# A change to a kernel

A Trainium2 kernel in raw Bass. Each change is traced through the code before it is run; then its result is given, and at the end why.

## The inputs

From the reference program:

~~~python
D_MODEL = 1024
BATCH = 1
SEQ = 256
DEPTH = 2
N_MIXERS = 2
N_CONV_LAYERS = (DEPTH + 1) // 2
N_ATTN_LAYERS = DEPTH // 2
N_HEADS = 16
HEAD_DIM = D_MODEL // N_HEADS
MOBA_BLOCK = 256
MOBA_TOP_K = 3
Q_CHUNK = 64
CONV_WIDTH = 31
D_FF = 4 * D_MODEL
N_MOD = 6
EPS = 1e-6
GRID_W = 64
CTX_LEN = 256
CHUNK = 128
A_WIDTH = 2 * D_MODEL
A_GROUPS = 8
A_GW = A_WIDTH // A_GROUPS
HEAD_DIM_2 = 64
N_HEADS_2 = D_MODEL // HEAD_DIM_2
N_KV_HEADS = N_HEADS_2 // 4
GQA_GROUP = N_HEADS_2 // N_KV_HEADS
B_WIDTH = N_HEADS_2 * HEAD_DIM_2
KV_WIDTH = N_KV_HEADS * HEAD_DIM_2
WINDOW = 128
ATT_BLOCK = 128
BAND = ATT_BLOCK + 2 * WINDOW
ROPE_AXIS_DIM = HEAD_DIM_2 // 2
ROPE_BASE = 10000.0
LN_EPS = 1e-5
NEG_INF = -1e30
_drawn_inputs = setup_inputs
def setup_inputs(seed=0):
    out = dict(first_inputs(seed))
    for name, value in second_inputs(seed + 1).items():
        if name != "x":
            out[name + "_2"] = value
    return out
def setup_inputs(seed=0):
    import zlib
    import numpy as np
    out = dict(_drawn_inputs(seed))
    spreads = {}
    factors = {'conv_b_in': 8.0,
     'conv_dw_b': 7.645,
     'conv_ln_b': 8.0,
     'conv_b_out': 8.0,
     'attn_q_norm_g': 8.0,
     'attn_k_norm_g': 6.382,
     'ctx_2': 8.0,
     'c_ctx_2': 4.108,
     'ada_b_2': 8.0,
     'ln_b_2': 4.027,
     'a_ln_g_2': 8.0,
     'a_ln_b_2': 8.0,
     'a_b_s_2': 8.0,
     'b_w_in_2': 2.703,
     'b_sink_2': 64.0,
     'b_w_out_2': 2.768}
    for name, (base, spread) in spreads.items():
        noise = np.random.default_rng([zlib.crc32(name.encode()), seed]).standard_normal(out[name].shape)
        drawn = base * np.exp(spread * noise) if base else spread * noise
        out[name] = __import__('jax').numpy.asarray(drawn.astype(out[name].dtype))
    for name, factor in factors.items():
        out[name] = (out[name] * factor).astype(out[name].dtype)
    return out
~~~

## The kernel

This version passes the check below. Parts that the changes do not touch are left out, as marked.

~~~python
import math
from contextlib import ExitStack
import numpy as np
import concourse.bass as bass
from concourse import mybir
P = 128
D = 1024
KT = D // P
T = 256
UC = 256
UNIT = KT * UC
RING = 4
SPLITS = 2
PAIRS = 3
# ... lines 15 to 36 left out
UNITS = []
for j in range(4):
    UNITS += [("conv_a", j), ("conv_g", j)]
CONV_OUT = len(UNITS)
# ... lines 41 to 57 left out
MIX_B = len(UNITS)
# ... lines 59 to 62 left out
NW = len(UNITS)
# ... lines 64 to 171 left out
RS_PAIR = {1: (CONV_OUT + 1) % PAIRS, 5: (MIX_B + 1) % PAIRS, 7: (NW + 1) % PAIRS}
# ... lines 173 to 185 left out
CONST = {}
# ... lines 187 to 199 left out
def build(nc, stream, first_in, cols_in, cond_in, const_in, x_in, ctx_in, ws_in, bs_in, out):
    with ExitStack() as ctx:
        def sb(name, shape, dt=F32):
            return ctx.enter_context(nc.sbuf_tensor(name, shape, dt))
        def sem(name):
            return ctx.enter_context(nc.semaphore(name))
# ... lines 206 to 213 left out
        HT = sb("HT", [P, KT * T])
# ... lines 215 to 236 left out
        token_rs = sb("token_rs", [P, 2])
        token_d = sb("token_d", [P, 2, 2])
        sm = sb("sm", [P, 3, 12])
        prod = ctx.enter_context(nc.psum_tensor("prod", [P, PAIRS, 1024], F32))
        misc = ctx.enter_context(nc.psum_tensor("misc", [P, 2, 512], F32))
# ... lines 242 to 247 left out
        first_mu, rest = rows[:, 0, :], rows[:, 1, :]
# ... lines 249 to 252 left out
        ones = con[:, CONST["ones"]:CONST["ones"] + P]
# ... lines 254 to 280 left out
        ROPED = [(Q[:, 2 * j:2 * j + 2, :], Q_hi[:, 2 * j:2 * j + 2, :], Q_lo[:, 2 * j:2 * j + 2, :])
# ... lines 282 to 285 left out
        H = HT[:, :].rearrange("p (k t) -> p k t", k=KT)
# ... lines 287 to 343 left out
        centred = sem("centred")
# ... lines 345 to 355 left out
        var_prep = sem("var_prep")
# ... lines 357 to 431 left out
        def pair(w):
            return prod[:, w % PAIRS, :]
        def conv_bank(j):
            if j == 3:
                return tiles(CONV_OUT - 1, T)
            bank = prod[:, 2, 0:2 * T] if j == 2 else misc[:, j, :]
# ... lines 438 to 447 left out
        def value_bank(c, t):
            if c % 2:
                return prod[:, 1, 512 * t:512 * (t + 1)] if t < 2 else misc[:, t - 2, :]
            return prod[:, 2 if t < 2 else 0, 512 * (t % 2):512 * (t % 2 + 1)]
# ... lines 452 to 454 left out
        def score_pair(p):
            return prod[:, 0 if p % 2 else 2, :]
# ... lines 457 to 460 left out
        def _(sp):
# ... lines 462 to 507 left out
            for k in range(0, KT, 2):
                sp.wait_ge(h_final, k + 2)
                sp.dma_start(out[:, k:k + 2, :], H[:, k:k + 2, :]).then_inc(out_stored, 16)
            sp.wait_ge(out_stored, 16 * (KT // 2))
        @block.scalar
        def _(act):
# ... lines 514 to 521 left out
            def squares(n, src, dst, ready, tiles_=range(KT)):
                for k in tiles_:
                    ready(k)
                    A(dst[:, k, :], src[:, k, :], ACT.Square).then_inc(sq_ready, 1)
            def rstd(n):
                _, var, rs, _ = stat_rows(n)
                if n in BY_TOKEN:
                    var = rs = token_rs[:, :]
                if n not in (2, 3, 4) and n not in FIRST_MEAN:
                    nc.scalar.preload_act_table(ACT.Sqrt)
                act.wait_ge(var_prep, VAR_DONE[n])
                A(rs, var, ACT.Sqrt).then_inc(rstd_ready, 1)
            def square_pairs(n, src, which):
                for k in which:
                    act.wait_ge(centred, 8 * LN_INDEX[n] + k + 2)
                    A(H[:, k:k + 2, :], src[:, k:k + 2, :], ACT.Square).then_inc(sq_ready, 2)
            def biased_hi(n, s, bias, src=H, c=0, first=None, which=range(KT)):
                first = 8 * n if first is None else first
                for k in which:
                    act.wait_ge(h_scaled, first + k + 1)
                    A(XH[:, k, c:c + T], src[:, k, :], ACT.Identity, bias=bias(k))\
                        .then_inc(acts_hi, 1)
            def modulated_hi(m, src, c, which):
                for k in which:
                    A(XH[:, k, c:c + T], src[:, k, :], ACT.Identity, bias=mod2[:, 0, m, k:k + 1],
# ... lines 547 to 584 left out
            def drain(w):
# ... lines 586 to 605 left out
                elif kind == "conv_out":
                    j = u[1]
                    act.wait_ge(mod_step, MOD_DONE[2])
                    if j < 2:
                        act.wait_ge(drained["dve"], DRAINED[CONV_OUT - 1][1])
# ... lines 611 to 631 left out
                elif kind in ("q", "k"):
                    j = u[1]
                    dst, sq = (Q, H) if kind == "q" else (K1, C)
# ... lines 635 to 681 left out
                if n in (2, 3, 4):
                    squares(n, X, H, lambda k: act.wait_ge(x_updated, LAST_XU[n] + k + 1),
# ... lines 684 to 693 left out
            def attention_1(a, b):
                for p in range(a, b):
                    if 5 <= p < KT + 5:
                        k = p - 5
                        act.wait_ge(alibi_out, k + 1)
                        A(XH[:, k, 0:T], misc[:, k % 2, 0:T], ACT.Copy).then_inc(acts_hi, 1)
# ... lines 700 to 709 left out
                    if 2 <= p < KT + 2:
                        h = p - 2
                        act.wait_ge(alibi_turned, 2 * h + 1)
                        A(PT1[0][:, h % 2, :], prod[:, 1, 0:3 * P], ACT.Copy).then_inc(alibi_copied_act, 1)
# ... lines 714 to 717 left out
            def roped_tiles_hi(a, b):
                for n in range(a, b):
                    src, hi, _ = ROPED[n]
                    act.wait_ge(roped, 3 * (n + 1))
                    A(hi, src, ACT.Copy).then_inc(roped_hi, 1)
            def copy_turned(h):
                for off in range(2):
                    act.wait_ge(pair_turned, 2 * h + off + 1)
                    A(PT2[:, off, h % 2, :], prod[:, 1, 512 * off:512 * (off + 1)], ACT.Copy)\
                        .then_inc(pair_copied, 1)
            def attention_2(a, b):
                for p in range(a, b):
                    if p == 2:
                        roped_tiles_hi(4, 5)
                    if p >= 6 and p % 2 == 0:
                        k = (p - 6) // 2
                        act.wait_ge(o_gated, k + 1)
                        A(XH[:, k, 0:T], H[:, k, :], ACT.Copy).then_inc(acts_hi, 1)
# ... lines 736 to 748 left out
            def boundary(n):
# ... lines 750 to 754 left out
                elif n == CONV_OUT:
                    nc.scalar.preload_act_table(ACT.Sqrt)
                    square_pairs(1, CV, (0, 2, 4))
                    squares(1, CV, H, lambda k: act.wait_ge(centred, k + 1), (6, 7))
                    rstd(1)
                    for k in range(KT + 1):
                        if k < KT:
                            act.wait_ge(h_scaled, 8 + k + 1)
                            A(TS[:, k, :], H[:, k, :], ACT.Silu, bias=cl("conv_ln_b", k))\
# ... lines 764 to 769 left out
                elif n == MIX_A:
                    act.wait_ge(row_sums, 1)
                    act.wait_ge(f_lo, 32)
                    A(RSB, misc[:, :, :].rearrange("p a (b c) -> p (a b) c", c=P), ACT.Copy)\
# ... lines 774 to 776 left out
                elif n == MIX_B:
                    squares(5, X, H, lambda k: act.wait_ge(x_updated, XU_A + 28 + k - 5), (6, 7))
                    rstd(5)
                    biased_hi(5, 8, lambda k: shift3[:, 0, k:k + 1], H, 0, 56)
# ... lines 781 to 791 left out
            squares(0, X, H, lambda k: None)
            rstd(0)
            nc.scalar.preload_act_table(ACT.Sigmoid)
            for q in range(4):
                act.wait_ge(h_scaled, 2 * q + 2)
                act.wait_ge(mod_step, 3 * (q + 1))
                for k in (2 * q, 2 * q + 1):
                    A(H[:, k, :], H[:, k, :], ACT.Identity, bias=mod1[:, 0, k:k + 1],
                      scale=mod1[:, 1, k:k + 1]).then_inc(h_ready, 1)
                act.wait_ge(h_ready, 2 * q + 2)
                A(XH[:, 2 * q:2 * q + 2, 0:T], H[:, 2 * q:2 * q + 2, :], ACT.Copy).then_inc(acts_hi, 2)
            split_hi(FIRST_UNITS)
            for s in range(FIRST_UNITS, NW + 2):
# ... lines 805 to 814 left out
                if s == CONV_OUT + 1:
                    shift_copies(3, (1, 2))
                    split_hi(CONV_OUT)
                    shift_copies(3, (3,))
                    conv_copy(1)
                if s == MIX_B:
                    act.wait_ge(groups_summed, 1)
                    A(groups_5, misc[:, 0, T:2 * T], ACT.Copy, scale=1.0 / CHANS).then_inc(groups_copied, 1)
                if FIRST_UNITS < s < NW and s not in AHEAD and s not in BEHIND and s != CONV_OUT:
                    split_hi(s)
                if s in (MIX_B + 2, MIX_B + 4):
                    c = T if s == MIX_B + 2 else 0
                    act.wait_ge(groups_summed, 2 if s == MIX_B + 2 else 3)
                    A(groups_6, misc[:, 1, c:c + T], ACT.Copy, scale=1.0 / CHANS).then_inc(groups_copied, 1)
# ... lines 829 to 878 left out
            squares(7, X, H, lambda k: act.wait_ge(x_updated, XU_B + k + 1), (6, 7))
            rstd(7)
            for k in range(KT):
                act.wait_ge(h_scaled, 72 + k + 1)
                A(H[:, k, :], H[:, k, :], ACT.Identity, bias=cl("ln_b_2", 8 + k)).then_inc(h_final, 1)
# ... lines 884 to 916 left out
        def _(dve):
            vec = nc.vector
            stt, ts, tt = vec.scalar_tensor_tensor, vec.tensor_scalar, vec.tensor_tensor
# ... lines 920 to 937 left out
            def dots(n, pieces=(0, 1)):
# ... lines 939 to 944 left out
                for i in pieces:
                    k = 2 * quarter + i
                    w = places[PLACE[n]][:, i * D:(i + 1) * D]
                    if block_no == 2:
                        vec.tensor_tensor_reduce(scrap, w, cond[:, 0, :], 1.0, 0.0, ALU.mult, ALU.add,
                                                 got[:, 0, k:k + 1]).then_inc(dot_done, 1)
                        dve.wait_ge(dot_done, count_dots())
                        ins = vec.tensor_tensor_reduce(w, w, cond[:, 1, :], 1.0, 0.0, ALU.mult, ALU.add,
                                                       got[:, 1, k:k + 1])
                    else:
                        ins = vec.tensor_tensor_reduce(w, w, cond[:, 0, :], 1.0, 0.0, ALU.mult, ALU.add,
# ... lines 956 to 966 left out
            def first_dots(part, q):
                i = FIRST_CHUNKS.index((part, q))
                for k in (2 * q, 2 * q + 1):
# ... lines 970 to 972 left out
                    ins = vec.tensor_tensor_reduce(w, w, cond[:, 0, :], 1.0, 0.0, ALU.mult, ALU.add,
# ... lines 974 to 978 left out
                if part == 1:
                    step(stt(out=m, in0=dot[:, 1, 0, 2 * q:2 * q + 2], scalar=1.0, in1=b, op0=ALU.add, op1=ALU.add))
                    dve.wait_ge(mod_step, count["mod"])
                    step(tt(m, m, cl("mix_g", 2 * q, 2), ALU.mult))
                else:
                    step(tt(m, dot[:, 0, 0, 2 * q:2 * q + 2], b, ALU.add))
            def add_first_squares():
                dve.wait_ge(sq_ready, KT)
                tt(H[:, 0:4, :], H[:, 0:4, :], H[:, 4:8, :], ALU.add).then_inc(first_added, 1)
                dve.wait_ge(first_added, 1)
                tt(H[:, 0:2, :], H[:, 0:2, :], H[:, 2:4, :], ALU.add).then_inc(first_added, 1)
            def scale_first():
                dve.wait_ge(rstd_spread, 1)
                for k in range(0, KT, 2):
                    tt(H[:, k:k + 2, :], X[:, k:k + 2, :], rs_row(0).unsqueeze(1).broadcast_to([P, 2, T]),
                       ALU.mult).then_inc(h_scaled, 2)
            def first_lo(q):
                dve.wait_ge(acts_hi, 2 * q + 2)
                tt(XL[:, 2 * q:2 * q + 2, 0:T], H[:, 2 * q:2 * q + 2, :],
                   XH[:, 2 * q:2 * q + 2, 0:T].bitcast(F32), ALU.subtract).then_inc(acts_lo, 2)
            def finish_vector(vi):
                block_no, layer, part = VECTORS[vi]
                dve.wait_ge(unit_consumed, consumed(LAST_CHUNK[vi]))
                if block_no == 1:
# ... lines 1003 to 1005 left out
                    if part in (1, 4):
                        step(stt(out=m, in0=got, scalar=1.0, in1=b, op0=ALU.add, op1=ALU.add))
                        dve.wait_ge(mod_step, count["mod"])
                        step(tt(m, m, cl("mix_g" if part == 1 else "mlp_g", 8 * layer, 8), ALU.mult))
                    else:
                        step(tt(m, got, b, ALU.add))
# ... lines 1012 to 1014 left out
                else:
                    for i in range(2):
                        got = dot[:, vi % 2, i, :]
                        b = cl("ada_b_2", 8 * (3 * layer + part), 8)
                        step(stt(out=mod2[:, 3 * layer + part, i, :], in0=got,
                                 scalar=1.0 if part == 1 else 0.0, in1=b, op0=ALU.add, op1=ALU.add))
                    if (layer, part) == (1, 1):
# ... lines 1022 to 1027 left out
                        for i in range(2):
                            step(tt(shift3[:, i, :], shift3[:, i, :], mod2[:, 3, i, :], ALU.add))
# ... lines 1030 to 1035 left out
            def centre(n, src):
# ... lines 1037 to 1039 left out
                ts(mu, bank[:, T:2 * T], 1.0 / D, None, ALU.mult).then_inc(mean_ready, 1)
                dve.wait_ge(mean_ready, m + 1)
                for k in range(KT):
                    tt(src[:, k, :], src[:, k, :], mu, ALU.subtract).then_inc(centred, 1)
            def take_first_mean(n, src, count):
                dve.wait_ge(first_summed, FIRST_INDEX[n] + 1)
                ts(first_mu, misc[:, 0, T:2 * T], 1.0 / (P * FIRST_MEAN[n]), None, ALU.mult).then_inc(mean_ready, 1)
                dve.wait_ge(mean_ready, LN_INDEX[n] + 1)
                for k in range(0, count, 2):
                    tt(src[:, k:k + 2, :], src[:, k:k + 2, :], first_mu.unsqueeze(1).broadcast_to([P, 2, T]),
                       ALU.subtract).then_inc(centred, 2)
            def add_squares(n, which):
                got = 3 * FIRST_INDEX[n]
                for i in which:
                    if i > 0:
                        dve.wait_ge(squares_added, got + i)
                    dve.wait_ge(sq_ready, 8 * n + (4, 6, 7)[i])
                    a, b = ((0, 2), (0, 2), (0, 1))[i]
                    c = (2, 4, 6)[i]
                    tt(H[:, a:b, :], H[:, a:b, :], H[:, c:c + b - a, :], ALU.add).then_inc(squares_added, 1)
            def take_rest_mean(n, src, eps):
                m = FIRST_INDEX[n]
                off = misc[:, 1, T:2 * T].unsqueeze(1).broadcast_to([P, 2, T])
                def recentre(k):
                    stt(out=src[:, k:k + 2, :], in0=off, scalar=-1.0 / D, in1=src[:, k:k + 2, :],
                        op0=ALU.mult, op1=ALU.add).then_inc(recentred, 1)
# ... lines 1066 to 1081 stand in the diff
                dve.wait_ge(rest_summed, m + 1)
                recentre(0)
                recentre(2)
                return recentre
            def add_rest(n, src):
                dve.wait_ge(x_updated, {5: XU_A + 30, 7: XU_B + 8}[n])
                tt(rest, src[:, 6, :], src[:, 7, :], ALU.add).then_inc(rest_added, 1)
            def variance(n, eps):
                _, var, _, bank = stat_rows(n)
                dve.wait_ge(stat_done, STAT_DONE[n])
                if n in BY_TOKEN:
                    var, bank = token_rs[:, :], misc[:, :, 0]
                else:
                    bank = bank[:, 0:T]
                ts(var, bank, 1.0 / D, eps, ALU.mult, ALU.add).then_inc(var_prep, 1)
                dve.wait_ge(var_prep, VAR_DONE[n] - 1)
                vec.reciprocal(var, var).then_inc(var_prep, 1)
# ... lines 1099 to 1108 left out
            def scale_tile(n, k, src, dst, gain):
                if n in FIRST_MEAN:
                    dve.wait_ge(recentred, 4 * FIRST_INDEX[n] + k // 2 + 1)
                stt(out=dst[:, k, :], in0=src[:, k, :], scalar=gain(k),
                    in1=rs_row(n) if n in BY_TOKEN else stat_rows(n)[2], op0=ALU.mult, op1=ALU.mult).then_inc(h_scaled, 1)
            def scale_and_split(n, s, src, dst, gain, bias, c=0, a=0, b=KT, recentre=None):
# ... lines 1115 to 1117 left out
                for k in range(a, b + 1):
                    if k < b:
                        scale_tile(n, k, src, dst, gain)
                    if recentre is not None and k in (1, 3):
                        recentre(k + 3)
                    if k >= a + 1:
                        dve.wait_ge(acts_hi, SET[s] + k)
                        stt(out=XL[:, k - 1, c:c + T], in0=dst[:, k - 1, :], scalar=bias(k - 1),
                            in1=XH[:, k - 1, c:c + T].bitcast(F32), op0=ALU.add, op1=ALU.subtract)\
                            .then_inc(acts_lo, 1)
            def modulate_and_split(s, m, src, c, first, a):
                for k in range(a, a + 3):
                    if k < a + 2:
                        ts(H[:, k, :], src[:, k, :], mod2[:, 1, m, k:k + 1],
                           mod2[:, 0, m, k:k + 1], ALU.mult, ALU.add).then_inc(h_scaled, 1)
                    if k >= a + 1:
                        dve.wait_ge(h_scaled, first + k)
                        dve.wait_ge(acts_hi, SET[s] + k)
                        tt(XL[:, k - 1, c:c + T], H[:, k - 1, :], XH[:, k - 1, c:c + T].bitcast(F32),
                           ALU.subtract).then_inc(acts_lo, 1)
            def join(w):
# ... lines 1139 to 1144 left out
                tt(dst, tiles(w, T), dst, ALU.add).then_inc(drained["sum"], 1)
            def drain(w, parts=(0, 1)):
# ... lines 1147 to 1152 left out
                if kind == "conv_g":
# ... lines 1154 to 1156 left out
                    for i in range(2):
                        k = 2 * j + i
                        ins = stt(out=U[:, k, PAD:PAD + T], in0=tiles(w - 1, T)[:, i, :],
                                  scalar=cl("conv_b_in", k), in1=g[:, i * T:(i + 1) * T],
                                  op0=ALU.add, op1=ALU.mult)
                    ins.then_inc(drained["dve"], 1)
                elif kind == "conv_out":
                    j = u[1]
                    for i in range(2):
                        k = 2 * j + i
                        dve.wait_ge(y_ready, k + 1)
                        update_x(lambda: tt(X[:, k, :], X[:, k, :], e[:, i * T:(i + 1) * T],
                                                  ALU.add))
# ... lines 1170 to 1175 left out
                elif kind in ("w2", "wo", "b_out"):
# ... lines 1177 to 1179 left out
                    for i in range(2):
# ... lines 1181 to 1199 left out
                        update_x(lambda: stt(out=X[:, k, :], in0=y[:, i, :],
                                                   scalar=g, in1=X[:, k, :], op0=ALU.mult,
                                                   op1=ALU.add))
# ... lines 1203 to 1222 left out
                elif kind == "a_out":
# ... lines 1224 to 1228 left out
                    for m, buf in enumerate((X, C)):
                        if m not in parts:
                            continue
                        for i in range(2):
# ... lines 1233 to 1240 left out
                            update_x(lambda: stt(
                                out=buf[:, k, :], in0=tiles(w, 2 * T)[:, i, m * T:(m + 1) * T],
                                scalar=mod2[:, 2, m, k:k + 1], in1=buf[:, k, :],
                                op0=ALU.mult, op1=ALU.add))
# ... lines 1245 to 1256 left out
            def rope(bank, dst, index):
# ... lines 1258 to 1262 left out
                tt(r, misc[:, bank, :].rearrange("p (i t) -> p i t", i=2), s2, ALU.mult)\
# ... lines 1264 to 1266 left out
                tt(dst, dst, r, ALU.add).then_inc(roped, 1)
                dve.wait_ge(roped, 3 * index + 3)
            def roped_tiles_lo(a, b):
                for n in range(a, b):
                    src, hi, lo = ROPED[n]
                    dve.wait_ge(roped_hi, n + 1)
                    tt(lo, src, hi.bitcast(F32), ALU.subtract).then_inc(roped_lo, 1)
            def qk_norm(w):
                if w == QKV + 4:
                    dve.wait_ge(q_sum, 1)
                    ts(rq, misc[:, 0, 0:T], 1.0 / DH, EPS, ALU.mult, ALU.add).then_inc(q_prep, 1)
                    dve.wait_ge(q_prep, 1)
                    vec.reciprocal(rq, rq).then_inc(q_prep, 1)
                if w == QKV + 5:
                    dve.wait_ge(q_rstd, 1)
                    ts(rq, rq, slopes, None, ALU.mult).then_inc(q_prep, 1)
                if w in (QKV + 6, QKV + 7):
                    for b in range(2):
# ... lines 1285 to 1287 left out
                        tt(dst, dst, misc[:, b, :].rearrange("p (i t) -> p i t", i=2), ALU.mult)\
                            .then_inc(q_final, 1)
                if w == QKV + 8:
                    dve.wait_ge(k_sum, 1)
                    ts(rk, misc[:, 0, 0:T], 1.0 / DH, EPS, ALU.mult, ALU.add).then_inc(k_prep, 1)
                    dve.wait_ge(k_prep, 1)
                    vec.reciprocal(rk, rk).then_inc(k_prep, 1)
                if w in (QKV + 9, QKV + 10):
                    for b in range(2):
# ... lines 1297 to 1299 left out
                        stt(out=dst, in0=dst, scalar=gqk[:, 0:1],
                            in1=misc[:, b, :].rearrange("p (i t) -> p i t", i=2), op0=ALU.mult,
                            op1=ALU.mult).then_inc(k_final, 1)
            def norm_values():
# ... lines 1304 to 1307 left out
                ts(vr[:, :], mv[:, :, 1], LN_EPS, None, ALU.add).then_inc(v_prep, 1)
# ... lines 1309 to 1311 left out
                for t in range(4):
                    ts(VA[:, t, :], VA[:, t, :], mv[:, t, 0:1], vr[:, t:t + 1], ALU.subtract,
                       ALU.mult).then_inc(v_normed, 1)
            def mix_values(j):
                n = 7 * j
                for i in range(2):
                    stt(out=RR[:, i, :], in0=RSB[:, j, :], scalar=cl("a_ln_b", 2 * j + i),
                        in1=BS[:, j, :], op0=ALU.mult, op1=ALU.add).then_inc(g_dve, 1)
                dve.wait_ge(g_dve, n + 2)
                dve.wait_ge(mixed, j + 1)
                for i in range(2):
                    stt(out=SM[:, i, :].rearrange("p (c q) -> p c q", c=4),
                        in0=misc[:, i, :].rearrange("p (c q) -> p c q", c=4),
                        scalar=cl("a_ln_g", 2 * j + i),
                        in1=RR[:, i, :].unsqueeze(1).broadcast_to([P, 4, P]),
                        op0=ALU.mult, op1=ALU.add).then_inc(g_dve, 1)
# ... lines 1328 to 1332 left out
            def mix_gates(j, w):
# ... lines 1334 to 1336 left out
                ts(TZ, TZ, 0.5, 0.5, ALU.mult, ALU.add).then_inc(g_dve, 1)
# ... lines 1338 to 1346 left out
            def attention_1(a, b):
                dve.wait_ge(params_loaded, 112)
                for p in range(a, b):
                    def maxima(off):
                        b = p % 3
                        slope = 2.0 ** (-8.0 * (2 * p + off + 1) / HEADS)
                        for t, (a, c) in enumerate(((0, P), (P, 3 * P))):
                            i = 2 * off + t
                            vec.tensor_tensor_reduce(
                                S1[off][:, b, a:c], score_pair(p)[:, 512 * off + a:512 * off + c],
                                alibi[:, a:c], -slope, 3.0e38, ALU.add, ALU.min,
# ... lines 1358 to 1363 left out
                    if p >= 5 and p < KT + 5:
                        k = p - 5
                        dve.wait_ge(acts_hi, SET[4] + k + 1)
                        tt(XL[:, k, 0:T], misc[:, k % 2, 0:T], XH[:, k, 0:T].bitcast(F32),
# ... lines 1368 to 1370 left out
                    if 1 <= p <= KT:
# ... lines 1372 to 1375 left out
                        for t, (a, c) in enumerate(((0, P), (P, 3 * P))):
                            m = S1[0][:, e, a:c]
                            ts(m, m, sm[:, e, 8 + t:9 + t], None, ALU.mult).then_inc(alibi_scaled_dve, 1)
                    if 2 <= p < KT + 2:
                        h = p - 2
                        dve.wait_ge(alibi_turned, 2 * h + 2)
                        vec.tensor_copy(PT1[1][:, h % 2, :], prod[:, 1, 512:512 + 3 * P])\
                            .then_inc(alibi_copied_dve, 1)
            def scale_even(p):
# ... lines 1385 to 1389 left out
                ts(m, m, sm[:, e, 4:5], None, ALU.mult).then_inc(scaled_dve, 1)
            def attention_2(a, b):
                dve.wait_ge(sink_negated, 1)
                for p in range(a, b):
                    if p == 2:
                        scale_even(2)
                    if p < HEADS:
# ... lines 1397 to 1400 left out
                        for off in range(2):
                            h = head_of(k, off)
                            vec.tensor_tensor_reduce(
                                S2[off][:, b, 0:512], score_pair(p)[:, 512 * off:512 * (off + 1)],
                                window[:, t, :], -SCALE, neg_sink[:, h:h + 1], ALU.add, ALU.min,
# ... lines 1406 to 1410 left out
                    if p >= 5 and p % 2 == 1:
                        k = (p - 5) // 2
                        dve.wait_ge(pair_out, 2 * (k + 1))
                        tt(H[:, k, :], misc[:, k % 2, 0:T], SZ[:, k, :], ALU.mult).then_inc(o_gated, 1)
                    if p >= 6 and p % 2 == 0:
                        k = (p - 6) // 2
                        dve.wait_ge(acts_hi, SET[10] + k + 1)
                        tt(XL[:, k, 0:T], H[:, k, :], XH[:, k, 0:T].bitcast(F32), ALU.subtract)\
                            .then_inc(acts_lo, 1)
            def boundary(n):
                if n in (MLP0, QKV, MLP1):
# ... lines 1422 to 1424 left out
                    scale_and_split(i, s, X, H, lambda k: mod1[:, scale, k:k + 1],
                                    lambda k: mod1[:, shift, k:k + 1])
                elif n == CONV_OUT:
                    def take_conv(k):
                        stt(out=CV[:, k, :], in0=conv_bank(k // 2)[:, k % 2, :], scalar=cl("conv_dw_b", k),
                            in1=first_mu, op0=ALU.add, op1=ALU.subtract).then_inc(centred, 1)
# ... lines 1431 to 1436 left out
                    tt(rest, CV[:, 4, :], CV[:, 5, :], ALU.add).then_inc(rest_added, 1)
# ... lines 1438 to 1441 left out
                    tt(rest, rest, CV[:, 6, :], ALU.add).then_inc(rest_added, 1)
# ... lines 1443 to 1446 left out
                    tt(rest, rest, CV[:, 7, :], ALU.add).then_inc(rest_added, 1)
                    recentre = take_rest_mean(1, CV, EPS)
                    dve.wait_ge(rstd_spread, BY_TOKEN.index(1) + 1)
                    for k in range(KT + 2):
                        if k < KT:
                            scale_tile(1, k, CV, H, lambda k: cl("conv_ln_g", k))
# ... lines 1453 to 1461 left out
                elif n == MIX_B:
                    add_rest(5, X)
                    recentre = take_rest_mean(5, X, LN_EPS)
                    scale_and_split(5, 8, X, H, lambda k: gain3[:, 0, k:k + 1],
# ... lines 1466 to 1491 left out
            for s in range(FIRST_UNITS, NW + 2):
# ... lines 1493 to 1501 left out
                if s == CONV_OUT + 1:
# ... lines 1503 to 1505 left out
                    split_lo(CONV_OUT)
                if s < NW:
                    while at < WHERE[s] - (s == CONV_OUT):
# ... lines 1509 to 1512 left out
                    if s > FIRST_UNITS and s not in AHEAD and s not in BEHIND and s != CONV_OUT:
                        split_lo(s)
                    if s != CONV_OUT:
# ... lines 1516 to 1546 left out
                if s in (MIX_B + 6, MIX_B + 7):
                    dve.wait_ge(rs_copied, 1)
                    for k in range(4 * (s - (MIX_B + 6)), 4 * (s - (MIX_B + 5))):
                        stt(out=X[:, k, :], in0=X[:, k, :], scalar=cl("ln_g_2", k),
# ... lines 1551 to 1565 left out
                    modulate_and_split(7, 0, X, 0, 48, 2 * j)
            add_rest(7, X)
            recentre = take_rest_mean(7, X, LN_EPS)
            dve.wait_ge(rstd_spread, len(BY_TOKEN))
            for k in range(KT):
                scale_tile(7, k, X, H, lambda k: cl("ln_g_2", 8 + k))
                if k in (1, 3):
                    recentre(k + 3)
        @block.tensor
        def _(pe):
            mm = nc.tensor.matmul
            def sum_tiles(bank, c, src, ready, which=range(KT), count=KT, done=stat_done):
                for k in which:
                    ready(k)
                    ins = mm(misc[:, bank, c:c + T], ones, src[:, k, :], start=(k == 0),
                             stop=(k == count - 1), skip_group_check=True)
                if k == count - 1:
# ... lines 1583 to 1602 stand in the diff
                sum_tiles(1 if n == 6 else 0, 0, src,
                          lambda k: pe.wait_ge(sq_ready, 8 * n + k + 1), which)
            def early_sums(n, j):
                which = (2 * j, 2 * j + 1)
                if n == 5:
                    sum_tiles(0, T, X, lambda k: pe.wait_ge(x_updated, XU_A + 16 + 4 * j + 2), which,
                              FIRST_MEAN[5], first_summed)
                elif n == 7:
                    pe.wait_ge(o_gated, KT)
                    sum_tiles(0, T, X, lambda k: pe.wait_ge(x_updated, XU_B + k + 1), which,
                              FIRST_MEAN[7], first_summed)
                else:
# ... lines 1615 to 1621 stand in the diff
            def keep_busy(w, count):
                for _ in range(count):
                    mm(tiles(w, T)[:, 0, :], ones, con[:, 0:T], start=True, stop=True)
            def spread_rstd(n):
                pe.wait_ge(rstd_ready, n + 1)
                for b in range(2):
                    ins = mm(rs_row(n)[:, P * b:P * (b + 1)], token_rs[:, b:b + 1].broadcast_to([P, P]),
                             ident, start=True, stop=True)
                ins.then_inc(rstd_spread, 1)
            def group_sums(bank, c, src, ready, which, last):
                for k in which:
                    ready(k)
                    g = k % 4
                    ins = mm(misc[CHANS * g:CHANS * (g + 1), bank, c:c + T], ones[:, 0:CHANS], src[:, k, :],
                             start=(k < 4), stop=(k + 4 >= last), skip_group_check=True)
                if k == last - 1:
                    ins.then_inc(groups_summed, 1)
            def group_total(n, bank, c, src, done):
                pe.wait_ge(groups_copied, n)
                mm(misc[:, bank, c:c + T], ones, src, start=True, stop=True).then_inc(done, 1)
            def conv(j):
# ... lines 1643 to 1645 left out
                for i in range(2):
                    for q in range(STEPS):
                        for g in range(SHIFTS):
                            ins = mm(conv_bank(j)[CHANS * g:CHANS * (g + 1), i, :],
# ... lines 1650 to 1658 left out
            def three(out, lhs_hi, lhs_lo, rhs_hi, rhs_lo, start, stop):
                mm(out, lhs_hi, rhs_hi, start=start, stop=False)
                mm(out, lhs_hi, rhs_lo, start=False, stop=False)
                return mm(out, lhs_lo, rhs_hi, start=False, stop=stop)
            def joined(out, lhs_hi, lhs_lo, rhs, start, stop):
                mm(out.rearrange("p (h t) -> p h t", h=2), lhs_hi, rhs, start=start, stop=stop)
                return mm(out[:, 0:T], lhs_lo, rhs[:, 0, :], start=False, stop=stop, skip_group_check=True)
            def first_part(w, q):
# ... lines 1667 to 1669 left out
                for k in (2 * q, 2 * q + 1):
                    for i in range(2):
                        c = UC * k + P * i
                        ins = mm(tiles(w, T)[:, i, :], raw[:, w, c:c + P], H[:, k, :], start=(k == 0), stop=(k == KT - 1))
# ... lines 1674 to 1684 left out
            def unit(w):
# ... lines 1686 to 1701 left out
                keep_busy(w, KEEP_BUSY.get(w, 0))
                if w in SPREAD_IN:
                    n, count = SPREAD_IN[w]
                    spread_rstd(n)
                    keep_busy(w, count)
# ... lines 1707 to 1774 left out
            def head_sums(src, done):
                for parity in range(2):
                    for g in range(4):
                        ins = mm(misc[CHANS * g:CHANS * (g + 1), 0, 0:T], by_head[:, CHANS * parity:CHANS * (parity + 1)],
                                 src[:, 2 * g + parity, :], start=(parity == 0), stop=(parity == 1),
                                 skip_group_check=True)
                ins.then_inc(done, 1)
            def head_spread(half, r, final, done):
                if half:
                    pe.wait_ge(final, 2)
                for parity in range(2):
                    for b in range(2):
                        g = 2 * half + b
                        ins = mm(misc[:, b, T * parity:T * (parity + 1)],
# ... lines 1789 to 1791 left out
            def after(w):
                kind = UNITS[w][0]
                if w == QKV + 4:
# ... lines 1795 to 1797 left out
                    head_sums(H, q_sum)
# ... lines 1799 to 1808 left out
                if (kind == "a_u" and UNITS[w][1]) or UNITS[w] == ("a_z", 0):
# ... lines 1810 to 1813 left out
                    for i in range(2):
                        for t in range(4):
                            c = UC * j + P * i
                            ins = mm(misc[:, i, P * t:P * (t + 1)], VA[:, t, c:c + P], WS[:, j, :],
                                     start=True, stop=True)
                    ins.then_inc(mixed, 1)
                if kind == "b_z":
# ... lines 1821 to 1824 left out
                    mm(misc[:, ROPE_BANK[j], :], perm, Q[:, 2 * j:2 * j + 2, :], start=True, stop=True)\
                        .then_inc(turned, 1)
                    if j == 2:
                        pe.wait_ge(drained["act"], ACT_DONE[UNITS.index(("b_k", 0))])
                        pe.wait_ge(roped, 3 + 1)
                        mm(misc[:, 1, :], perm, K2[:, :, 0:T], start=True, stop=True)\
                            .then_inc(turned, 1)
            def attention_1(start, end):
                for p in range(start, end):
                    if p < KT:
# ... lines 1835 to 1840 left out
                        for t, (a, c) in enumerate(((0, P), (P, 3 * P))):
                            for off in range(2):
                                r = 64 * off
                                ins = mm(score_pair(p)[:, 512 * off + a:512 * off + c],
# ... lines 1845 to 1847 left out
                    if 2 <= p < KT + 2:
# ... lines 1849 to 1851 left out
                        for off in range(2):
# ... lines 1853 to 1855 left out
                            for c in range(3):
                                o = 512 * off + P * c
                                ins = nc.tensor.transpose(prod[:, 1, o:o + P],
                                                          S1[off][:, h % 3, P * c:P * (c + 1)], ident)
                            ins.then_inc(alibi_turned, 1)
                    if 3 <= p < KT + 3:
# ... lines 1862 to 1866 left out
                        for c, (t, a) in enumerate(((0, 0), (1, 0), (1, P))):
                            for off in range(2):
                                r = 64 * off
                                v = V1[:, a // P, DH * (2 * h + off):DH * (2 * h + off + 1)]
                                ins = mm(misc[r:r + DH, h % 2, P * t:P * (t + 1)], v,
# ... lines 1872 to 1874 left out
            def attention_2(start, end):
                for p in range(start, end):
                    if p < HEADS:
# ... lines 1878 to 1884 left out
                        for term in range(3):
                            for off in range(2):
# ... lines 1887 to 1889 left out
                                ins = mm(score_pair(p)[:, 512 * off:512 * (off + 1)], q, key,
                                         start=(term == 0), stop=(term == 2))
                        ins.then_inc(pair_scored, 1)
                    if 2 <= p < HEADS + 2:
# ... lines 1894 to 1896 left out
                        for off in range(2):
# ... lines 1898 to 1900 left out
                            for c in range(4):
                                o = 512 * off + P * c
                                ins = nc.tensor.transpose(prod[:, 1, o:o + P],
                                                          S2[off][:, h % 3, P * c:P * (c + 1)], ident)
                            ins.then_inc(pair_turned, 1)
                    if p >= 3:
                        h = p - 3
                        k, t = h // 2, h % 2
                        pe.wait_ge(pair_copied, 2 * (h + 1))
                        if k >= 2:
                            pe.wait_ge(o_gated, k - 1)
                        for c in range(4):
                            for off in range(2):
                                g = 2 * (k // 4) + off
                                ins = mm(misc[64 * off:64 * off + DH, k % 2, P * t:P * (t + 1)],
                                         V2[:, c, DH * g:DH * (g + 1)],
                                         PT2[:, off, h % 2, P * c:P * (c + 1)],
                                         start=(c == 0), stop=(c == 3))
                        ins.then_inc(pair_out, 1)
            def boundary(n):
                if n in (MLP0, QKV, MLP1):
                    for j in (2, 3):
                        early_sums({MLP0: 2, QKV: 3, MLP1: 4}[n], j)
                elif n == CONV_OUT:
                    conv(1)
                    conv_sums(0)
# ... lines 1927 to 1932 stand in the diff
                elif n == MIX_A:
                    pe.wait_ge(params_loaded, 112)
                    pe.wait_ge(late_loaded, 32)
                    for g in range(2):
                        ins = mm(misc[:, g, :], ones, WS[:, 4 * g:4 * (g + 1), :], start=True, stop=True)
                    ins.then_inc(row_sums, 1)
                elif n == MIX_B:
                    token_columns(5)
                elif n == B_OUT:
                    attention_2(2, HEADS + 3)
            pe.wait_ge(params_loaded, 32)
            pe.wait_ge(cond_sigmoid, 1)
            for b in range(2):
                ins = mm(prod[:, 2, 512 * b:512 * (b + 1)], ones[0:1, :], cond_row[:, 512 * b:512 * (b + 1)],
                         start=True, stop=True)
            ins.then_inc(cond_spread, 1)
            keep_busy(1, 9)
            pe.wait_ge(first_added, 2)
            for b in range(2):
                for k in range(2):
                    ins = mm(misc[:, b, 0:1], H[:, k, P * b:P * (b + 1)], ones[:, 0:1], start=(k == 0), stop=(k == 1))
            ins.then_inc(stat_done, 1)
            keep_busy(1, 2)
            spread_rstd(0)
            keep_busy(1, 5)
            pe.wait_ge(cond_ready, 1)
            first_part(0, 0)
            keep_busy(1, 3)
            first_part(1, 0)
            keep_busy(2, 4)
# ... lines 1963 to 1984 left out
def _unit(w, r0, c0):
    return w[r0:r0 + D, c0:c0 + UC].reshape(KT, P, UC).transpose(1, 0, 2).reshape(P, UNIT)
def _half(w, r0, c0):
    return w[r0:r0 + D // 2, c0:c0 + 2 * UC].reshape(KT // 2, P, 2 * UC).transpose(1, 0, 2).reshape(P, UNIT)
def _units(f):
# ... lines 1990 to 1993 left out
    bq = b_in[:, 0:D][:, rows]
    bz = b_in[:, D + 2 * UC:2 * D + 2 * UC][:, rows]
    bo = b_out[rows, :]
    A = 2 * D
    for u in UNITS:
        kind, j = u[0], u[-1]
        yield {
            "conv_a": lambda: _unit(conv_in, 0, UC * j),
            "conv_g": lambda: _unit(conv_in, 0, D + UC * j),
            "conv_out": lambda: _unit(conv_out, 0, UC * j),
            "w1": lambda: _unit(f["mlp_w1"][u[1]], 0, D * u[2] + UC * j),
            "w2": lambda: _unit(f["mlp_w2"][u[1]], D * u[2], UC * j),
            "q": lambda: _unit(qkv, 0, UC * j),
            "k": lambda: _unit(qkv, 0, D + UC * j),
            "v": lambda: _unit(qkv, 0, 2 * D + UC * j),
            "wo": lambda: _unit(wo, 0, UC * j),
            "a_u": lambda: _unit(a_in, 0, UC * j),
            "a_v": lambda: _half(a_in, D // 2 * (j % 2), A + 2 * UC * (j // 2)),
            "a_z": lambda: _unit(a_in, 0, 2 * A + UC * j),
            "a_out": lambda: _unit(a_out, D * u[1], UC * j),
            "b_q": lambda: _unit(bq, 0, UC * j),
            "b_k": lambda: _unit(b_in, 0, D),
            "b_v": lambda: _unit(b_in, 0, D + UC),
# ... lines 2017 to 2019 left out
def _stream(f):
    weights = list(_units(f))
    out = np.empty((NS, P, UNIT), np.float32)
    for n, s in enumerate(STREAM):
        if s[0] == "w":
            out[n] = weights[s[1]]
        else:
            block, layer, part = VECTORS[s[1]]
            w = f["ada_w" if block == 1 else "ada_w_2"][layer]
            c0 = D * part + 2 * P * s[2]
            out[n] = w[:, c0:c0 + 2 * P].T.reshape(2, P, D).transpose(1, 0, 2).reshape(P, UNIT)
    return out
def _first(f):
    out = np.empty((2 * len(FIRST_CHUNKS), P, D), np.float32)
    for i, (part, q) in enumerate(FIRST_CHUNKS):
        c0 = D * part + 2 * P * q
        out[2 * i:2 * i + 2] = f["ada_w"][0][:, c0:c0 + 2 * P].T.reshape(2, P, D)
# ... lines 2037 to 2039 left out
def _params(f):
# ... lines 2041 to 2051 left out
    taps = np.zeros((STEPS * SHIFTS, D), np.float32)
# ... lines 2053 to 2060 left out
def _constants():
# ... lines 2062 to 2066 left out
    put("ones", np.ones((P, P)))
# ... lines 2068 to 2098 left out
def kernel(**inputs):
# ... lines 2100 to 2102 left out
    arrays = {
# ... lines 2104 to 2106 left out
        "cond_rows": np.ascontiguousarray(np.broadcast_to(
            np.stack([f["c"][0], f["c_2"][0], f["c_ctx_2"]])[None], (P, 3, D))),
# ... lines 2109 to 2120 left out
    return np.ascontiguousarray(got.transpose(1, 0, 2).reshape(D, T).T)[None]
~~~

## The check

Each version is built for the chip and then run in the instruction-level simulator with its race detector on. The run must end, and the outputs must be finite and agree with the reference within bounds. A version can fail by a data race, a semaphore race, a deadlock, NaN or inf, wrong values, a read of memory that it has not written, or a refusal by the build. The simulator fills memory that was never written with NaN and refuses most reads of bytes that still belong to an earlier tile.

## Change 1, to the kernel above

~~~diff
--- before.py
+++ after.py
@@ -1066,16 +1066,16 @@
                 done = VAR_DONE[n] - 6
                 mean, less = token_d[:, 0, :], token_d[:, 1, :]
                 dve.wait_ge(squares_turned, m + 1)
-                ts(token_rs[:, :], misc[:, 0, 0:2], 1.0 / D, eps, ALU.mult, ALU.add).then_inc(var_prep, 1)
+                ts(token_rs[:, :], misc[:, 0, 0:T:P], 1.0 / D, eps, ALU.mult, ALU.add).then_inc(var_prep, 1)
                 dve.wait_ge(rest_turned, m + 1)
-                ts(mean, prod[:, RS_PAIR[n], 0:2], 1.0 / D, None, ALU.mult).then_inc(var_prep, 1)
+                ts(mean, prod[:, RS_PAIR[n], 0:T:P], 1.0 / D, None, ALU.mult).then_inc(var_prep, 1)
                 dve.wait_ge(var_prep, done + 2)
                 stt(out=less, in0=mean, scalar=-1.0, in1=mean, op0=ALU.mult, op1=ALU.mult).then_inc(var_prep, 1)
                 dve.wait_ge(var_prep, done + 3)
                 tt(less, less, token_rs[:, :], ALU.add).then_inc(var_prep, 1)
                 dve.wait_ge(var_prep, done + 4)
                 dve.wait_ge(stat_done, STAT_DONE[n])
-                stt(out=token_rs[:, :], in0=prod[:, RS_PAIR[n], 512:514], scalar=1.0 / D, in1=less,
+                stt(out=token_rs[:, :], in0=prod[:, RS_PAIR[n], 512:512 + T:P], scalar=1.0 / D, in1=less,
                     op0=ALU.mult, op1=ALU.add).then_inc(var_prep, 1)
                 dve.wait_ge(var_prep, done + 5)
                 vec.reciprocal(token_rs[:, :], token_rs[:, :]).then_inc(var_prep, 1)
@@ -1583,20 +1583,20 @@
                     ins.then_inc(done, 1)
             def token_columns(n):
                 def column(out, src, b, start, stop):
-                    return mm(out[:, b:b + 1], src[:, P * b:P * (b + 1)], ones[:, 0:1], start=start, stop=stop)
+                    return mm(out[:, P * b:P * (b + 1)], src[:, P * b:P * (b + 1)], ones, start=start, stop=stop)
                 m = FIRST_INDEX[n]
                 pe.wait_ge(squares_added, 3 * (m + 1))
                 for b in range(2):
                     for k in range(2):
-                        ins = column(misc[:, 0, 0:2], H[:, k, :], b, k == 0, k == 1)
+                        ins = column(misc[:, 0, 0:T], H[:, k, :], b, k == 0, k == 1)
                 ins.then_inc(squares_turned, 1)
                 pe.wait_ge(rest_added, REST_DONE[n])
                 for b in range(2):
-                    ins = column(prod[:, RS_PAIR[n], 0:2], rest, b, True, True)
+                    ins = column(prod[:, RS_PAIR[n], 0:T], rest, b, True, True)
                 ins.then_inc(rest_turned, 1)
                 pe.wait_ge(sq_ready, 8 * (n + 1))
                 for b in range(2):
-                    ins = column(prod[:, RS_PAIR[n], 512:514], H[:, KT - 1, :], b, True, True)
+                    ins = column(prod[:, RS_PAIR[n], 512:512 + T], H[:, KT - 1, :], b, True, True)
                 ins.then_inc(stat_done, 1)
                 mm(misc[:, 1, T:2 * T], ones, rest, start=True, stop=True).then_inc(rest_summed, 1)
             def sum_squares(n, src, which=range(KT)):
@@ -1615,7 +1615,7 @@
                     for k in which:
                         pe.wait_ge(sq_ready, 8 * n + k + 1)
                         for b in range(2):
-                            ins = mm(misc[:, b, 0:1], H[:, k, P * b:P * (b + 1)], ones[:, 0:1],
+                            ins = mm(misc[:, b, 0:P], H[:, k, P * b:P * (b + 1)], ones,
                                      start=(k == 0), stop=(k == KT - 1), skip_group_check=True)
                     if k == KT - 1:
                         ins.then_inc(stat_done, 1)
@@ -1927,6 +1927,7 @@
                     conv(2)
                     conv_sums(1)
                     conv(3)
+                    keep_busy(CONV_OUT + 1, 4)
                     token_columns(1)
                 elif n == WO:
                     attention_1(2, KT + 4)
~~~

### Trace

1. The hunks in order.
   - `take_rest_mean`: three DVE PSUM reads change from two adjacent columns to `0:T:P` or `512:512 + T:P`, in misc bank 0 and in both banks of `prod[:, RS_PAIR[n]]`.
   - `token_columns`: each product now has `ones` as its moving operand, and its output grows from 1 column to P columns. The ranges become misc[0] 0:256, prod 0:256 and prod 512:768.
   - `early_sums`, else branch: the output `misc[:, b, 0:1]` becomes `misc[:, b, 0:P]`.
   - PE `boundary(CONV_OUT)`: `keep_busy(CONV_OUT + 1, 4)` is added between `conv(3)` and `token_columns(1)`.
   - No semaphore, increment or wait changes.

2. Indices of the reads. `0:T:P` is 0:256:128, so columns 0 and 128, shape [P, 2]. `512:512 + T:P` is 512:768:128, so columns 512 and 640. The destinations `token_rs[:, :]`, `mean` and `less` are [P, 2], so the shapes agree. The last `stt` has one PSUM input (`in0`) and the SBUF input `less`. The Trainium skill (PSUM page) allows one PSUM tensor input per Vector instruction. The step is in the free dimension and the data are 4-byte words. Legal.

3. Values. For b=0, `out[:, 0:128]` = `src[:, 0:128].T @ ones`: row t, any column, is the sum over the 128 channels of token t. For b=1, `out[:, 128:256]` holds the sums of tokens 128..255. Columns 0 and 128 therefore hold what columns 0 and 1 held before. `ones` is `con[:, CONST["ones"]:... + P]`, filled by `np.ones((P, P))`, so all 128 columns are written. Earlier matmuls already use it whole as the stationary operand. The output slice [128, 128] matches stationary 128 by moving 128.

4. Does accumulation survive in `token_columns`? In misc[0], b=0 runs k=0 (start) and k=1 (stop), then b=1 starts. The second start clears the bank's bits, but b=0 is complete and the bits are not data. The data stay. Each pair's two `rest` columns and two last-square columns are single matmuls with start and stop. The largest output is 256 fp32 within a 512-word bank: 0:256 is in the first bank and 512:768 in the second. No bank is crossed.

5. Are misc[0] columns 2..255 live for n=1? `conv_bank(0)` is `misc[:, 0, :]`, copied by ScalarE's `conv_copy` into CV. `pe.wait_ge(squares_added, 3 * (m + 1))` stands before the writes. The third `add_squares` waits `sq_ready` 8n+7, so it follows squares of CV tiles 0..6, which follow the CV reads of conv banks 0, 1 and 2. `take_first_mean` reads `misc[:, 0, T:2 * T]`, disjoint from 0:256, and its result feeds `centred` and then the squares, so even its bank access is over.

6. For n=5 and n=7 the same wait orders `take_first_mean` before the write. With n=7, attention output in `misc[..., k % 2, 0:T]` is read to give `o_gated`, and `early_sums(7)` waits `pe.wait_ge(o_gated, KT)` before this. For n=5, among the printed readers, those for `groups_5` (misc[0] T:2T) and `groups_6` (misc[1]) do not touch misc[0] 0:256, but the first shares its bank, so disjoint columns do not clear it: its order comes from `pe.wait_ge(groups_copied, n)` in `group_total`. The `group_total` call sites are left out.

7. Prod ranges. `RS_PAIR[1]` = 9 % 3 = 0, taking CONV_OUT=8 from the eight units appended. A predecessor in a pair for n=5 would be an `a_out` unit, read as `tiles(w, 2 * T)[:, i, m * T:(m + 1) * T]`: i=0, m=0 is 0:256 and i=1, m=0 is 512:768. The widened outputs fill exactly the tiles whose first two columns the old outputs hit. Any reader that overlapped 0:2 or 512:514 is the reader that overlaps now, so the waits covering it cover the whole tile.

8. Do PE writes meet a DVE read in one bank? After `squares_turned`, DVE reads misc[0] while PE moves to prod 0:256. After `rest_turned`, DVE reads prod's first bank while PE writes its second bank and then misc[1] T:2T. DVE waits `stat_done` before reading 512/640 and `rest_summed` before misc[1]. PSUM writes land in issue order, and each increment sits on the last matmul. The longer writes change the time spent, not the pairing.

9. `early_sums` else branch, n=2, 3, 4. First trip k=0 starts in banks b=0 and 1, middle k=3 adds, last k=7 stops, each bank separately. `variance` reads `misc[:, :, 0]`: column 0 of both banks, with the same sum as before. Columns 1..127 are only extra copies. What could be live there? For n=4, attention's `misc[r:r + DH, h % 2, P * t:...]` was copied to XH/XL (`acts_hi`, `acts_lo`) before the wo units could update X, and the sums wait on squares of that X. For n=2 the conv banks were consumed before conv_out. The definition of `rs_row` is left out; the printed lines show no live reader in 1:128.

10. The added `keep_busy(9, 4)` writes `tiles(9, T)[:, 0, :]` in pair 0. Who used pair 0? Unit 6, conv_a 3, read by DVE in `drain(7)`: `in0=tiles(w - 1, T)[:, i, :]`, which writes U tiles 6 and 7 and increments `drained["dve"]`. `conv(3)` consumes those U tiles; its wait lines are left out, but the U data need that completion. PE then issues `keep_busy` behind it. The gate's Sigmoid input is unit 7's tile, pair 1; `conv_bank(2)` is pair 2 and `conv_bank(3)` is pair 1. No live value is in pair 0.

11. After `keep_busy`, `token_columns(1)` writes the same pair with start=True on the same engine, so the dummy values are overwritten before DVE's `rest_turned` read. The dummy reads `ones` and `con[:, 0:T]`, constants already read by PE at the start (`keep_busy(1, 9)`). Its matmuls carry start and stop, so no group stays open, and no semaphore count moves.

12. Weighing. No certain fault appears. The riskiest new access is `keep_busy(CONV_OUT + 1, 4)` into pair 0, closed by conv(3)'s dependence on `ins.then_inc(drained["dve"], 1)` of unit 7. Next is misc[0] 0:256, closed by `pe.wait_ge(squares_added, 3 * (m + 1))`. Residual doubt lies in the omitted `rs_row` and `group_total` placements. The forecast is that the version passes.

Verdict before the run: it passes the check (chance of passing: 85 in 100).

### Result

The version passed the check. It also gave the right result on a Trainium2 chip.

## Why change 1 passed

A near version failed with a data race:

~~~text
PsumBankConflict: PSUM bank conflict (core 0): PE WRITE(prod) and the earlier DVE READ(prod) both use PSUM bank 4, partitions 0-31, and nothing orders them: the earlier instruction is DVE instruction #125 and engine PE is only synchronized with DVE instructions through #114.
[cut]
~~~

From that version to this one:

~~~diff
--- before.py
+++ after.py
@@ -1928,5 +1928,5 @@
                     conv_sums(1)
                     conv(3)
-                    keep_busy(CONV_OUT, 4)
+                    keep_busy(CONV_OUT + 1, 4)
                     token_columns(1)
                 elif n == WO:
~~~

The place where this could most easily have broken is the added dummy work. `keep_busy` writes `tiles(w, T)[:, 0, :]`, and `pair(w)` picks `w % PAIRS`. With `CONV_OUT` = 8, `keep_busy(CONV_OUT + 1, 4)` lands in pair 9 % 3 = 0. Convolution results still being read lie elsewhere: `prod[:, 2, 0:2 * T]` for j = 2, and pair 7 % 3 = 1 for j = 3.

Pair 0 last held unit 6. DVE read it through `tiles(w - 1, T)` to make U tiles 6 and 7, which `conv(3)` consumes before the dummies; its wait lines are left out.

The near version used `keep_busy(CONV_OUT, 4)`, so 8 % 3 = 2. Pair 2 starts at bank 4, the bank in the message. The DVE read #125 is likely one of `take_conv`'s reads of `conv_bank(2)`. PE was synchronized only through #114, and the wait on `squares_added` stands later, inside `token_columns(1)`.

The deciding rule is the skill's PSUM page: two engines must be ordered per bank and quadrant. The message enforces it. The page says unordered overlap raises a collision error on the chip; the near version on a chip is not run.

The trace in hindsight. Step 10 decided it: the dummies go to pair 0, while `conv_bank(2)` is pair 2 and `conv_bank(3)` is pair 1. The near version's bank 4 agrees with that map for pair 2. Step 10 rested on the left-out waits of `conv(3)`, step 7 on a guess about the earlier reader of the pair for n=5 (it names none for n=7), and step 9 on the left-out `rs_row`. The passing run settles these doubts, and the doubt about `group_total`, for the race detector; the chip run shows a right result.

To carry over. When dummy matmuls are added as filler, compute which PSUM bank their unit index selects, and check that every other engine's last read of that bank is already ordered before that point on PE; a wait inside the call that follows comes too late.
